# A change to a kernel

A Trainium2 kernel in raw Bass for eight cores. Each change is traced through the code before it is run; then its result is given, and at the end why.

## The inputs

From the reference program:

~~~python
D_MODEL = 2048
BATCH = 4
SEQ = 4096
DEPTH = 1
PLE_DIM = 256
D_FF = 4 * D_MODEL
EPS = 1e-6
GLA_HEADS = 4
GLA_KEY_W = D_MODEL // 4
GLA_VAL_W = D_MODEL // 2
GLA_DK = GLA_KEY_W // GLA_HEADS
GLA_DV = GLA_VAL_W // GLA_HEADS
GATE_RANK = 16
GATE_TAU = 16.0
CHUNK = 64
SB_W = D_MODEL // 2
SB_DH = 128
SB_HEADS = SB_W // SB_DH
SB_BLOCK = 128
IN_SPLITS = (GLA_KEY_W, GLA_KEY_W, GLA_VAL_W, GATE_RANK, GLA_VAL_W,
             SB_W, SB_W, SB_W, D_MODEL, D_MODEL)
IN_W = sum(IN_SPLITS)
kernel_name = "hybrid_gla_stickbreaking_gated_block"
def setup_inputs(seed: int = 0) -> dict:
    key = jax.random.key(seed)
    ks = jax.random.split(key, 20)
    def w(k, shape, fan_in):
        return jax.random.normal(k, shape, jnp.float32) * (fan_in ** -0.5)
    def gain(k, n):
        return 1.0 + 0.02 * jax.random.normal(k, (DEPTH, n), jnp.float32)
    return {
        "x": jax.random.normal(ks[0], (BATCH, SEQ, D_MODEL), jnp.float32),
        "p": jax.random.normal(ks[1], (DEPTH, BATCH, SEQ, PLE_DIM), jnp.float32),
        "norm_mix_pre": gain(ks[2], D_MODEL),
        "norm_mix_post": gain(ks[3], D_MODEL),
        "w_in": w(ks[4], (DEPTH, D_MODEL, IN_W), D_MODEL),
        "w_gate_up": w(ks[5], (DEPTH, GATE_RANK, GLA_KEY_W), GATE_RANK),
        "b_gate": 0.1 * jax.random.normal(ks[6], (DEPTH, GLA_KEY_W), jnp.float32),
        "gla_norm": gain(ks[7], GLA_DV),
        "w_branch_gla": w(ks[8], (DEPTH, GLA_VAL_W, D_MODEL), GLA_VAL_W),
        "w_branch_sb": w(ks[9], (DEPTH, SB_W, D_MODEL), SB_W),
        "w_out": w(ks[10], (DEPTH, D_MODEL, D_MODEL), D_MODEL),
        "norm_mlp_pre": gain(ks[11], D_MODEL),
        "norm_mlp_post": gain(ks[12], D_MODEL),
        "w_mlp_up": w(ks[13], (DEPTH, D_MODEL, D_FF), D_MODEL),
        "w_mlp_down": w(ks[14], (DEPTH, D_FF, D_MODEL), D_FF),
        "norm_ple": gain(ks[15], D_MODEL),
        "w_ple_gate": w(ks[16], (DEPTH, D_MODEL, D_MODEL), D_MODEL),
        "w_ple_proj": w(ks[17], (DEPTH, PLE_DIM, D_MODEL), PLE_DIM),
    }
~~~

## The kernel

This version passes the check below. Parts that the changes do not touch are left out, as marked.

~~~python
import numpy as np
import concourse.bass as bass
import concourse.mybir as mybir
from concourse.bass_utils import run_bass_kernel_spmd
from contextlib import ExitStack
from dataclasses import dataclass
F32 = mybir.dt.float32
BF16 = mybir.dt.bfloat16
AF = mybir.ActivationFunctionType
ALU = mybir.AluOpType
EPS = 1e-6
NSLOT = 5
SCALE = float(128 ** -0.5)
G_PRE, G_POST, G_MPRE, G_MPOST, G_PLE, G_GLA = 0, 16, 32, 48, 64, 80
NA = 24
class Marks:
    def __init__(self, nc, es, table):
        self.nc = nc
        self.es = es
        self.table = table
        self.made = {}
        self.handles = {}
        self.count = {}
    def handle(self, sem):
        if sem not in self.handles:
            self.handles[sem] = self.es.enter_context(self.nc.semaphore(sem))
        return self.handles[sem]
    def tick(self, sem, *events, by=1):
        self.count[sem] = self.count.get(sem, 0) + by
        for ev in events:
            self.made[ev] = (sem, self.count[sem])
        return self.handle(sem), by
    def at(self, *event):
        if self.table is None:
            return None, 0
        return self.table[event]
class Engine:
    def __init__(self, e, marks):
        self.e = e
        self.marks = marks
        self.seen = {}
    def wait_ge(self, sem, val):
        if sem is None or self.seen.get(sem, 0) >= val:
            return
        self.seen[sem] = val
        self.e.wait_ge(self.marks.handle(sem), val)
# ... lines 47 to 70 left out
    def __init__(self):
        self.uses = [0] * 8
        self.turn = [0] * 8
        self.n = 0
        self.held = set()
    def take(self, pool):
        b = min((b for b in pool if b not in self.held), key=lambda b: self.turn[b])
        self.uses[b] += 1
        self.touch(b)
        return b, self.uses[b]
    def touch(self, b):
        self.n += 1
        self.turn[b] = self.n
# ... lines 84 to 88 left out
    out, done, k = [], 0.0, 0
    resting = False
    for it in base:
# ... lines 92 to 113 left out
    for it in base:
# ... lines 115 to 130 left out
class Plan:
    def __init__(self):
        self.panels = []
        self.steps = []
        self.loads = []
        self.items = []
    def dense(self, kind, J, t, c, pans=(), q=0, atoms=4, u=16.0):
        x = Chunk(kind, J, t, c, pans=tuple(pans), q=q, atoms=atoms)
        return [Item("mm", u / atoms, J, t, c, a, x) for a in range(atoms)]
    def prep(self, J, t):
        return [Item("xprep", 0, J, t, f) for f in range(8)] + [Item("rstd_x", 6.0, J, t)]
    def two(self, kind, name, g, J, t, **kw):
        p = (name, g)
        return self.dense(kind, J, t, 2 * (g % 8 if name in ("up", "dn") else g), pans=(p,), **kw) + self.dense(kind, J, t, 2 * (g % 8 if name in ("up", "dn") else g) + 1, pans=(p,), **kw)
    def tm_half(self, kind, name, half, J, t):
        out = []
        for blk in range(4):
            out.extend(self.dense(kind, J, t, 4 * half + blk, pans=((name, 2 * half), (name, 2 * half + 1))))
        return out
    def proj_head(self, J, t):
        own = t == 1
        L = []
# ... lines 153 to 169 left out
    def proj_tail(self, J, t):
        L = []
        for g in range(4):
            L += self.two("sk", "sk", g, J, t)
        for half in range(2):
            L += self.tm_half("sv", "sv", half, J, t)
        if t == 1:
            for g in range(4):
                L += self.two("sq", "sq", g, J, t)
        return L
    def gla(self, J):
        L = []
        for m in range(8):
            if m % 2 == 1:
                ob = {}
                L.append(Item("gla_sc", 1.0, J, 1, m))
                for b2 in range(2):
                    L.append(Item("gla_o", 2.0, J, 1, m, b2, x=ob))
                L.append(Item("gla_ss", 2.0, J, 1, m, x=ob))
            for b2 in range(2):
                L.append(Item("gla_kv", 1.0, J, m % 2, m, b2))
        return L
    def att(self, J):
# ... lines 193 to 205 left out
        L = []
# ... lines 207 to 221 left out
    def norm(self, J, which, att):
        L = [Item("rstd", 4.0, J, which, 0, rest=True)]
        name = "up" if which == 0 else "pg"
        order = (2, 1, 3, 4) if att else (2, 1, 3, 4, 5)
        held = [Chunk(name, J, 1, n, pans=((name, n // 2),)) for n in range(len(order))]
        group = dict(order=order, held=held, sb=5 if att else 6)
        for c in range(16):
            L.append(Item("nchunk", len(held), J, which, c, x=group, rest=True))
            if c % 2 == 0 and c:
                L.append(Item("npair", 4.0, J, which, c // 2 - 1, x=group, rest=True))
        L.append(Item("npair", 4.0, J, which, 7, x=group, rest=True))
        L.append(Item("nrstd", 0, J, which, x=group, rest=True))
        return L, [Item("evac", 0, J, 1, x.c, x=x) for x in held]
    def dense_stage(self, J, att):
        L = []
        for fp in range(8):
# ... lines 238 to 242 left out
        for fp in range(8):
            L += self.two("out", "out", fp, J, 1)
        N, evacs = self.norm(J, 0, att)
        L += N + evacs
        h = len(evacs)
        for q in range(4):
            for fp in range(8):
                L += [i for i in self.two("up", "up", 8 * q + fp, J, 1, q=q) if q or i.c >= h]
            if q == 3:
                L.append(Item("hload", 0, J))
            for fp in range(8):
                L += self.two("dn", "dn", 8 * q + fp, J, 1, q=q)
        L.append(Item("hload2", 0, J))
        N, evacs = self.norm(J, 1, att)
        L += N
        h = len(evacs)
        tail = []
        for c in range(18):
            if c < h:
                tail.append(evacs[c])
            elif c < 16:
                tail += [it for it in self.two("pg", "pg", c // 2, J, 1) if it.c == c]
            if c >= 2:
                tail += self.dense("pp", J, 1, c - 2, atoms=1, u=2.0)
        return L, tail
    def order(self):
        A = [Item("setup")]
        A += self.prep(0, 0)[:8]
        for J in range(4):
            D = []
            if J >= 2:
                D, tail = self.dense_stage(J - 2, True)
                D += spread(tail, self.prep(J, 0), 0.0, 1.0)
            N = self.proj_head(J, 0) + self.proj_tail(J, 0)
            if J == 0:
                N = N[:4] + self.prep(0, 0)[8:] + N[4:]
            D += spread(N, self.prep(J, 1), 0.1, 0.95)
            if J >= 1:
                D = spread(D, pieces, 0.015 if J >= 2 else 0.0, 0.98)
            A += D
            A += self.proj_head(J, 1)
            T = spread(self.proj_tail(J, 1), self.gla(J), 0.0, 0.95)
            if J == 0:
                T = spread(T, self.prep(1, 0), 0.0, 0.95)
            first, pieces = self.att(J)
            A += T + first
            A.append(Item("decs", 0, J))
        D, tail = self.dense_stage(2, True)
        A += spread(D + tail, pieces, 0.015, 0.98)
        D, tail = self.dense_stage(3, False)
        A += D + tail
        self.items = with_middles(A)
    def place(self):
        B = Banks()
# ... lines 297 to 300 left out
        for n, it in enumerate(self.items):
# ... lines 302 to 333 left out
                it.bank = B.take((4 + it.a,))
            if it.op == "qk":
                x["z"] = B.take((3, 4, 5))
            if it.op == "av" and x["first"]:
                x["head"]["po"] = B.take((6 + gh % 2,))
                gh += 1
            if it.op in ("xprep", "hload"):
                it.bank = nx
                nx += 2 if it.op == "hload" else 1
            chunks = []
            if it.op == "mm" and it.a == 0:
                chunks = [x]
            if it.op == "nchunk" and it.c == 0:
# ... lines 347 to 366 left out
def build_once(table):
    nc = bass.Bass("TRN2", target_bir_lowering=False)
    def dram(name, shape, dt=F32, kind="ExternalInput"):
        return nc.dram_tensor(name, shape, dt, kind=kind).ap()
    xs = dram("xs", [8, 128, 8192])
    pp = dram("pp", [4, 128, 1024])
# ... lines 373 to 384 left out
    rbd = dram("rbd", [4, 128, 512], F32, "Internal")
# ... lines 386 to 388 left out
    items = plan.items
    with ExitStack() as es:
        e = es.enter_context
        M = Marks(nc, es, table)
        tick, at = M.tick, M.at
        pe, act, dve, pool, sp = (Engine(x, M) for x in (nc.tensor, nc.scalar, nc.vector, nc.gpsimd, nc.sync))
        def sb(name, shape, dt):
            return e(nc.sbuf_tensor(name, shape, dt))
        ring = [sb("ring%d" % i, [128, 4096], BF16) for i in range(NSLOT)]
        xst = [sb("xst%d" % i, [128, 1024], F32) for i in range(2)]
        rb = [sb("rb%d" % i, [128, 512], F32) for i in range(3)]
        acc = [sb("acc%d" % i, [128, 512], F32) for i in range(2)]
# ... lines 401 to 403 left out
        decs = sb("decs", [128, 9, 4], F32)
        gains = sb("gains_sb", [128, 96], F32)
# ... lines 406 to 420 left out
        def carve(area, off_kb, shape, dt):
            nel = int(np.prod(shape[1:]))
            nbytes = nel * (4 if dt == F32 else 2)
            lo = int(off_kb * 1024)
            assert lo + nbytes <= areas[area] * 1024
            v = raw[area][0:shape[0], lo // 2: (lo + nbytes) // 2]
            if dt == F32:
                v = v.bitcast(F32)
            if len(shape) == 3:
                v = v.rearrange("p (a b) -> p a b", a=shape[1])
            elif len(shape) == 4:
                v = v.rearrange("p (a b c) -> p a b c", a=shape[1], b=shape[2])
            return v
        S2 = ("S0", "S1")
        uO = [carve(s, 0, [128, 16, 512], BF16) for s in S2]
        oaT = [carve(s, 16, [128, 8, 512], BF16) for s in S2]
        qob = [carve(s, 24, [128, 8, 512], BF16) for s in S2]
        fT = [[carve(s, 2 * c, [128, 512], F32) for c in range(16)] for s in S2]
        fP = [[carve(s, 4 * c, [128, 1024], F32) for c in range(8)] for s in S2]
        st_ = [[carve(s, 24 + 2 * i, [128, 512], F32) for i in range(4)] for s in S2]
        xq = [[carve(s, 8 * i, [128, 2048], F32) for i in range(4)] for s in S2]
        uN = [carve("B", 0, [128, 16, 512], BF16), carve("S1", 16, [128, 16, 512], BF16)]
        gv = [carve("B", 16, [128, 4, 1024], BF16), carve("B", 0, [128, 4, 1024], BF16)]
        ktok = [carve("B", 24, [128, 4, 512], BF16), carve("B", 28, [128, 4, 512], BF16)]
        kiT = [carve("B", 28, [128, 4, 512], BF16), carve("B", 8, [128, 4, 512], BF16)]
        qdT = carve("B", 12, [128, 4, 512], BF16)
        sg = [carve("B", 2 * i, [128, 512], F32) for i in range(8)]
# ... lines 448 to 469 left out
        SPS = [carve("W", 6 + i, [128, 512], BF16) for i in range(2)]
        Ab = [carve("W", 8 + i, [128, 512], BF16) for i in range(2)]
        Kt = [carve("W", 10 + 4 * i, [128, 2, 512], BF16) for i in range(2)]
        Vt = [carve("W", 12 + 4 * i, [128, 2, 4, 128], BF16) for i in range(2)]
        ps = [e(nc.psum_tensor("ps%d" % i, [128, 512], F32)) for i in range(8)]
        def U(J, t):
            return uO[J % 2] if t else uN[J == 1]
        def rx(t):
            return rb[0] if t else rb[2]
        def hx(c, n):
            if c < 8:
                return hq[c // 4][:, (c % 4) * 512:(c % 4 + 1) * 512]
            if c < 12:
                k = c - 8
                return xst[(n + k // 2) % 2][:, (k % 2) * 512:(k % 2 + 1) * 512]
            return hq[2][:, (c - 12) * 512:(c - 11) * 512]
        hn = {it.J: it.bank for it in items if it.op == "hload"}
        def tensor_program():
            mm = nc.tensor.matmul
            def chunk_atom(x, a):
                b, k = x.bank
                bk = ps[b]
                if a == 0:
# ... lines 493 to 515 left out
                elif kind in ("brg", "brs"):
                    O = oaT[J % 2] if kind == "brg" else qob[J % 2]
# ... lines 518 to 560 left out
            for it in items:
# ... lines 562 to 655 left out
                elif it.op == "qk":
# ... lines 657 to 662 left out
                    Q = qob[J % 2]
# ... lines 664 to 694 left out
        def scalar_program():
            fn = nc.scalar.activation
            sqn = 0
            def square_acc(ac, first, src, *key, also=()):
                nonlocal sqn
                if first:
                    fn(out=ac[:], in_=src, func=AF.Square).then_inc(*tick("act_first_square", ("sq0",) + key))
                    return
                n = sqn
                sqn += 1
                if n >= 2:
                    act.wait_ge(*at("sqt_added", n - 2))
                fn(out=sqt[:, (n % 2) * 512:(n % 2 + 1) * 512], in_=src, func=AF.Square).then_inc(*tick("act_square", ("sqt", n), *also))
            def rstd(b, k, r, *key):
                act.wait_ge(*at("full", b, k))
                fn(out=r[:], in_=ps[b][:], func=AF.Ln, scale=1.0 / 2048, bias=EPS).then_inc(*tick("act_rstd_ln", ("free", b, k), ("rln",) + key))
                act.wait_ge(*at("rln", *key))
                fn(out=r[:], in_=r[:], func=AF.Exp, scale=-0.5).then_inc(*tick("act_rstd", ("r",) + key))
            def sigmoid_end(t, *key):
                act.wait_ge(*at("den", *key))
                fn(out=t[:], in_=t[:], func=AF.Ln).then_inc(*tick("act_sig_ln", ("sln",) + key))
                act.wait_ge(*at("sln", *key))
                fn(out=t[:], in_=t[:], func=AF.Exp, scale=-1.0).then_inc(*tick("act_sigmoid", ("sig",) + key))
            def chunk_out(x):
# ... lines 719 to 792 left out
                elif kind == "pg":
                    tt = pt[c % 4]
                    act.wait_ge(*at("gate_in", J, c))
                    fn(out=tt[:], in_=tt[:], func=AF.Exp, scale=-1.0).then_inc(*tick("act_sig_exp", ("ex", "pg", J, c)))
            for it in items:
                J, t, c, x = it.J, it.t, it.c, it.x
# ... lines 799 to 801 left out
                    s = 4 * ((c // 2) % 2) + 2 * (x.kind == "gb") + c % 2
                    tt = st_[J % 2][2 * (c % 2) + 1] if x.kind == "go" else pt[c % 4] if x.kind == "pg" else sg[s]
                    sigmoid_end(tt, x.kind, J, c)
                elif it.op == "xprep":
                    act.wait_ge(*at("xst", it.bank))
                    for i in range(2):
                        square_acc(acc[1], c == 0 and i == 0, xst[it.bank % 2][:, i * 512:(i + 1) * 512], J, t, "x", also=[("x_squared", it.bank)] if i else [])
                elif it.op == "rstd":
                    b, k = it.bank
                    act.wait_ge(*at("rb_stored", min(J + 1, 3)))
                    rstd(b, k, rb[0], "m", J, t)
                elif it.op == "rstd_x":
                    b, k = it.bank
                    if t == 0 and J:
                        act.wait_ge(*at("ks", J - 1, 0, 7))
                    if t and J >= 1:
                        act.wait_ge(*at("q", J - 1, 7))
# ... lines 819 to 822 left out
                    if J:
                        for cc in range(8):
                            act.wait_ge(*at("vs", J - 1, t, cc))
                    fn(out=rT[:, t, :], in_=ps[b][:, 0:4], func=AF.Ln, scale=1.0 / 2048, bias=EPS).then_inc(*tick("act_rstd_ln", ("free", b, k), ("rTln", J, t)))
                    act.wait_ge(*at("rTln", J, t))
                    fn(out=rT[:, t, :], in_=rT[:, t, :], func=AF.Exp, scale=-0.5).then_inc(*tick("act_rstd", ("rT", J, t)))
                elif it.op == "nchunk":
                    kind = "up" if t == 0 else "pg"
                    T = mT if t == 0 else fT[J % 2]
# ... lines 832 to 883 left out
        def vector_program():
            V = nc.vector
            sqn = 0
            accn = {0: None, 1: None}
            def square_add(ai, first, *key):
                nonlocal sqn
                if first:
                    accn[ai] = ("sq0",) + key
                    return None
                n = sqn
                sqn += 1
                dve.wait_ge(*at("sqt", n))
                dve.wait_ge(*at(*accn[ai]))
                ev = ("sqt_added", n)
                accn[ai] = ev
                return V.tensor_tensor(out=acc[ai][:], in0=acc[ai][:], in1=sqt[:, (n % 2) * 512:(n % 2 + 1) * 512], op=ALU.add), ev
            def sigmoid_mid(t, *key):
                dve.wait_ge(*at("ex", *key))
                V.tensor_scalar(out=t[:], in0=t[:], scalar1=1e18, scalar2=1.0, op0=ALU.min, op1=ALU.add).then_inc(*tick("dve_sig_den", ("den",) + key))
            def chunk_out(x):
# ... lines 904 to 925 left out
                    V.tensor_tensor(out=st_[J % 2][2 * (c % 2)][:], in0=bk[:], in1=rx(1)[:], op=ALU.mult).then_inc(*tick("dve_scaled", ("scaled", "go", J, c), ("free", b, k)))
# ... lines 927 to 932 left out
                elif kind == "gk":
# ... lines 934 to 937 left out
                    dve.wait_ge(*at("enb_r", J, t, c))
                    V.tensor_tensor(out=kiT[t][:, c, :], in0=bk[:], in1=enb[c % 2][:], op=ALU.mult).then_inc(*tick("dve_ki", ("ki", J, t, c), ("free", b, k)))
                elif kind == "gq":
                    dve.wait_ge(*at("full", b, k))
                    dve.wait_ge(*at("eb_r", J, c))
                    V.scalar_tensor_tensor(out=qdT[:, c, :], in0=bk[:], scalar=SCALE, in1=eb[c % 2][:], op0=ALU.mult, op1=ALU.mult).then_inc(*tick("dve_qd", ("qd", J, c), ("free", b, k)))
                elif kind == "ktr":
                    dve.wait_ge(*at("full", b, k))
                    V.tensor_copy(out=ktok[t][:, c, :], in_=bk[:].bitcast(BF16)[:, 0:512]).then_inc(*tick("dve_kt", ("kt", J, t, c), ("free", b, k)))
                elif kind == "sk":
                    dve.wait_ge(*at("full", b, k))
                    V.tensor_tensor(out=kst[:, c, :], in0=bk[:], in1=rx(t)[:], op=ALU.mult).then_inc(*tick("dve_k", ("free", b, k), ("ks", J, t, c)))
                elif kind == "sv" and not x.alt:
                    dve.wait_ge(*at("full", b, k))
                    V.tensor_scalar(out=vst[:, (c // 4) * 4:(c // 4) * 4 + 4, c % 4, :], in0=bk[:].rearrange("p (h d) -> p h d", h=4), scalar1=rT[:, t, c % 4:c % 4 + 1], scalar2=None, op0=ALU.mult).then_inc(*tick("dve_v", ("free", b, k), ("vs", J, t, c)))
                elif kind == "sq":
                    dve.wait_ge(*at("full", b, k))
                    V.scalar_tensor_tensor(out=qob[J % 2][:, c, :], in0=bk[:], scalar=SCALE, in1=rx(1)[:], op0=ALU.mult, op1=ALU.mult).then_inc(*tick("dve_q", ("free", b, k), ("q", J, c)))
                elif kind in ("ga", "gb"):
                    fp, i = c // 2, c % 2
                    dve.wait_ge(*at("full", b, k))
                    dve.wait_ge(*at("gate_rms", J))
                    if c >= 4:
                        dve.wait_ge(*at("y", J, c - 4))
                    V.tensor_tensor(out=sg[4 * (fp % 2) + 2 * (kind == "gb") + i][:], in0=bk[:], in1=rb[1][:], op=ALU.mult).then_inc(*tick("dve_scaled", ("scaled", kind, J, c), ("free", b, k)))
                elif kind in ("brg", "brs"):
                    fp, i = c // 2, c % 2
                    gate = "ga" if kind == "brg" else "gb"
                    tt = sg[4 * (fp % 2) + 2 * (kind == "brs") + i]
                    dve.wait_ge(*at("full", b, k))
                    dve.wait_ge(*at("sig", gate, J, c))
                    V.tensor_tensor(out=tt[:], in0=bk[:], in1=tt[:], op=ALU.mult).then_inc(*tick("dve_gated", ("gated", gate, J, c), ("free", b, k)))
                elif kind == "out":
                    dve.wait_ge(*at("full", b, k))
# ... lines 972 to 975 left out
                elif kind == "up":
# ... lines 977 to 981 left out
                    else:
                        dve.wait_ge(*at("h1_stored", J, 12 + n))
                    V.scalar_tensor_tensor(out=rt[n % 4][:], in0=bk[:], scalar=0.0, in1=rb[1][:], op0=ALU.max, op1=ALU.mult).then_inc(*tick("dve_relu", ("relu", J, n), ("free", b, k)))
                elif kind == "dn":
                    F = fT[J % 2][c]
# ... lines 987 to 1011 left out
            for it in items:
                J, t, c, x = it.J, it.t, it.c, it.x
                if it.op == "setup":
# ... lines 1015 to 1019 left out
                    V.memset(Tst[:], 0.0)
                    V.memset(decs[:], 1.0).then_inc(*tick("dve_setup", ("onesf",)))
                elif it.op == "mm" and it.a == x.atoms - 1 or it.op == "evac":
                    chunk_out(x)
# ... lines 1024 to 1027 left out
                elif it.op == "end":
                    if J and c == 0:
                        dve.wait_ge(*at("ob", J - 1, 7))
                    dve.wait_ge(*at("sig", "go", J, c))
                    V.tensor_tensor(out=silu_g[:, c, :], in0=st_[J % 2][2 * (c % 2)][:], in1=st_[J % 2][2 * (c % 2) + 1][:], op=ALU.mult).then_inc(*tick("dve_silu", ("silu", J, c)))
                elif it.op == "xprep":
                    dve.wait_ge(*at("xst", it.bank))
                    dve.wait_ge(*at("gains"))
                    for i in range(2):
                        cc = 2 * c + i
                        if t and J >= 2:
                            dve.wait_ge(*at("y_stored", J - 2, cc // 2))
                        V.tensor_scalar(out=U(J, t)[:, cc, :], in0=xst[it.bank % 2][:, i * 512:(i + 1) * 512], scalar1=gains[:, G_PRE + cc:G_PRE + cc + 1], scalar2=None,
                                        op0=ALU.mult).then_inc(*tick("dve_u", ("u", J, t, cc)))
                    for i in range(2):
                        got = square_add(1, c == 0 and i == 0, J, t, "x")
                        if got:
                            got[0].then_inc(*tick("dve_square_added", got[1], *([("sumsq_x", J, t)] if c == 7 and i else [])))
                elif it.op == "nchunk":
                    T = mT[c] if t == 0 else fT[J % 2][c]
# ... lines 1048 to 1054 left out
                    dve.wait_ge(*at("r", "m", J, t))
                    V.scalar_tensor_tensor(out=T[:], in0=T[:], scalar=gains[:, gi + c:gi + c + 1], in1=rb[0][:], op0=ALU.mult, op1=ALU.mult).then_inc(*tick("dve_normed", ("hn", J, t, c)))
                    dve.wait_ge(*at("hn", J, t, c))
                    done = [("h", J, t, c)]
                    if t and c in (9, 11):
                        done.append(("xst_free", hn[J] + (c - 9) // 2))
                    V.tensor_tensor(out=T[:], in0=T[:], in1=add, op=ALU.add).then_inc(*tick("dve_residual", *done))
                elif it.op == "npair":
                    dve.wait_ge(*at("psq", J, t, c))
# ... lines 1064 to 1126 left out
        def gpsimd_program():
            G = nc.gpsimd
            issued = 0
            def panel_load():
                nonlocal issued
                p = issued
                issued += 1
                if p >= NSLOT:
                    pool.wait_ge(*at("panel_done", p - NSLOT))
                name, i = plan.panels[p]
                G.dma_start(out=ring[p % NSLOT][:], in_=wd[name][i]).then_inc(*tick("ring%d_loaded" % (p % NSLOT), ("panel", p), by=16))
            for it in items:
                J, t, c, x = it.J, it.t, it.c, it.x
                if it.op == "setup":
                    G.dma_start(out=wglr[:], in_=w_glr).then_inc(*tick("wglr_loaded", ("wglr",), by=16))
                    while issued < NSLOT:
                        panel_load()
                    for buf, lo, ev in ((idb, 0, "idb"), (negM, 128, "negM"), (negUb, 256, "negU"), (maskC, 512, "maskC")):
                        G.dma_start(out=buf[:], in_=consts_d[:, lo:lo + 128]).then_inc(*tick(ev + "_loaded", (ev,), by=16))
                elif it.op == "mm" and it.a == x.atoms - 1 or it.op == "evac":
                    if x.kind == "brs":
                        fp, i = x.c // 2, x.c % 2
                        s = 4 * (fp % 2) + i
                        pool.wait_ge(*at("gated", "ga", J, x.c))
                        pool.wait_ge(*at("gated", "gb", J, x.c))
                        if x.c == 0:
                            for h in range(8):
                                pool.wait_ge(*at("k_stored", last_proj(J)[0], last_proj(J)[1], h))
                            for half in range(2):
                                pool.wait_ge(*at("v_stored", last_proj(J)[0], last_proj(J)[1], half))
                        G.tensor_tensor(out=yT[:, x.c, :], in0=sg[s][:], in1=sg[s + 2][:], op=ALU.add).then_inc(*tick("pool_y", ("y", J, x.c)))
                    if x.kind == "pp":
                        pool.wait_ge(*at("embedded", J, x.c))
                        pool.wait_ge(*at("h", J, 1, x.c))
                        G.tensor_tensor(out=fT[J % 2][x.c][:], in0=fT[J % 2][x.c][:], in1=pt[x.c % 4][:], op=ALU.add).then_inc(*tick("pool_y_added", ("y_added", J, x.c)))
                    for _ in x.ends:
                        if issued < len(plan.panels):
                            panel_load()
                elif it.op == "hload2":
                    if J:
                        pool.wait_ge(*at("embedded", J - 1, 15))
                    G.dma_start(out=pT[:], in_=pp[J]).then_inc(*tick("pT_loaded", ("pT", J), by=16))
                elif it.op == "nchunk" and t == 1 and c == 3:
                    pool.wait_ge(*at("h", J, 1, 3))
                    G.dma_start(out=wpp[:], in_=w_pp).then_inc(*tick("wpp_loaded", ("wpp", J), by=16))
                elif it.op == "uu" and x["first"]:
                    if x["h"] < 2:
                        pool.wait_ge(*at("gla_end", J))
                    if x["h"] >= 2:
                        pool.wait_ge(*at("head_end", J, x["h"] - 2))
                    G.memset(SPS[x["h"] % 2][:], 0.0).then_inc(*tick("pool_suffix_zero", ("SPS_zero", J, x["h"])))
        def last_proj(J):
            return (min(J + 1, 3), 1)
        xsrc = {}
        xtile = {it.bank: (it.J, it.t, 2 * it.c + 1) for it in items if it.op == "xprep"}
        for it in items:
            if it.op == "xprep":
                xsrc[it.bank] = (xs[2 * it.J + it.t, :, it.c * 1024:(it.c + 1) * 1024], None)
            elif it.op == "hload":
                for k in range(2):
                    xsrc[it.bank + k] = (h1d[:, (4 + k) * 1024:(5 + k) * 1024], (it.J, 8 + 2 * k))
        def sync_program():
            S = nc.sync
            issued = 0
            def xst_load():
                nonlocal issued
                n = issued
                issued += 1
                src, h1 = xsrc[n]
                if n >= 2 and xsrc[n - 2][1] is None:
                    sp.wait_ge(*at("x_squared", n - 2))
                    sp.wait_ge(*at("u", *xtile[n - 2]))
                elif n >= 2:
                    sp.wait_ge(*at("xst_free", n - 2))
                done = [("xst", n)]
                if h1:
                    for i in range(2):
                        sp.wait_ge(*at("h1_stored", h1[0], h1[1] + i))
                        done.append(("hx", h1[0], h1[1] + i))
                S.dma_start(out=xst[n % 2][:], in_=src).then_inc(*tick("xst%d_loaded" % (n % 2), *done, by=16))
            def gate_rms_load(J):
                sp.wait_ge(*at("rb_stored", J))
                if J:
                    sp.wait_ge(*at("gate_in", J - 1, 15))
                S.dma_start(out=rb[1][:], in_=rbd[J]).then_inc(*tick("gate_rms_loaded", ("gate_rms", J), by=16))
            for it in items:
                J, t, c, x = it.J, it.t, it.c, it.x
                if it.op == "setup":
                    xst_load()
                    xst_load()
                    for buf, src, ev in ((gains, gains_d, "gains"), (triN, consts_d[:, 384:512], "triN"), (wg1sb, wg1, "wg1")):
                        S.dma_start(out=buf[:], in_=src).then_inc(*tick(ev + "_loaded", (ev,), by=16))
                elif it.op == "rstd_x" and t == 1:
                    sp.wait_ge(*at("r", "x", J, 1))
                    S.dma_start(out=rbd[J], in_=rb[0][:]).then_inc(*tick("rb_stored", ("rb_stored", J), by=16))
                elif it.op == "decs":
                    if J >= 1:
                        gate_rms_load(J - 1)
                elif it.op == "xprep":
                    if issued < len(xsrc) and xsrc[issued][1] is None:
                        xst_load()
                elif it.op == "mm" and it.a == x.atoms - 1 or it.op == "evac":
                    k = x.kind
                    if k == "sk":
                        sp.wait_ge(*at("ks", J, t, x.c))
                        S.dma_start(out=kcache[J, x.c, :, t, :], in_=kst[:, x.c, :]).then_inc(*tick("kst%d_stored" % x.c, ("k_stored", J, t, x.c), by=16))
                    if k == "sv" and x.c % 4 == 3:
                        half = x.c // 4
                        for blk in range(4):
                            sp.wait_ge(*at("vs", J, t, 4 * half + blk))
                        S.dma_start(out=vcache[J, 4 * half:4 * half + 4, :, t, :, :].rearrange("h p b d -> p h (b d)"),
                                    in_=vst[:, 4 * half:4 * half + 4, :, :].rearrange("p h b d -> p h (b d)")).then_inc(*tick("vst%d_stored" % half, ("v_stored", J, t, half), by=16))
                    if k == "pp":
                        sp.wait_ge(*at("y_added", J, x.c))
                        S.dma_start(out=y[J, :, x.c * 512:(x.c + 1) * 512], in_=fT[J % 2][x.c][:]).then_inc(*tick("y%d_stored" % x.c, ("y_stored", J, x.c), by=16))
                    if k == "pg" and x.c == 15 and J == 2:
                        gate_rms_load(3)
                elif it.op == "kvload":
                    lJ, h, Jk = plan.loads[c]
                    if h == 0 and Jk == lJ:
                        sp.wait_ge(*at("gla_end", J))
                    if c >= 2:
                        sp.wait_ge(*at("KV_used", c - 2))
                    for tt in range(2):
                        sp.wait_ge(*at("k_stored", Jk, tt, h))
                        sp.wait_ge(*at("v_stored", Jk, tt, h // 4))
                    S.dma_start(out=Kt[c % 2], in_=kcache[Jk, h]).then_inc(*tick("K%d_loaded" % (c % 2), ("K", c), by=16))
                    S.dma_start(out=Vt[c % 2], in_=vcache[Jk, h]).then_inc(*tick("V%d_loaded" % (c % 2), ("V", c), by=16))
                elif it.op == "xqload":
                    for cc in range(14, 16):
                        sp.wait_ge(*at("gated", "gb", J, cc))
                    for i in range(4):
                        S.dma_start(out=xq[J % 2][i][:], in_=xs[2 * J + 1, :, i * 2048:(i + 1) * 2048]).then_inc(*tick("xq%d_loaded" % i, ("xq", J, i), by=16))
                elif it.op == "nchunk" and t == 1 and c in (9, 11):
                    if issued < len(xsrc) and xsrc[issued][1] is None:
                        xst_load()
                elif it.op == "nchunk" and t == 0:
                    sp.wait_ge(*at("h", J, 0, c))
                    S.dma_start(out=h1d[:, c * 512:(c + 1) * 512], in_=mT[c][:]).then_inc(*tick("h1_%d_stored" % c, ("h1_stored", J, c), by=16))
                elif it.op == "hload":
                    sp.wait_ge(*at("a", J, 3, 15))
                    for i in range(2):
                        for cc in range(4 * i, 4 * i + 4):
                            sp.wait_ge(*at("h1_stored", J, cc))
                        S.dma_start(out=hq[i][:], in_=h1d[:, i * 2048:(i + 1) * 2048]).then_inc(*tick("hq%d_loaded" % i, *[("hx", J, cc) for cc in range(4 * i, 4 * i + 4)], by=16))
                    xst_load()
                    xst_load()
                elif it.op == "hload2":
                    sp.wait_ge(*at("dn_read", J, 3))
                    for cc in range(12, 16):
                        sp.wait_ge(*at("h1_stored", J, cc))
                    S.dma_start(out=hq[2][:], in_=h1d[:, 6144:8192]).then_inc(*tick("hq2_loaded", *[("hx", J, cc) for cc in range(12, 16)], by=16))
            for c in range(16):
                sp.wait_ge(*at("y_stored", 3, c))
        tensor_program()
        scalar_program()
# ... lines 1283 to 1286 left out
def build():
    made = build_once(None)[1]
    return build_once(made)[0]
def _fm(W):
    K, N = W.shape
    return np.ascontiguousarray(W.reshape(K // 128, 128, N // 256, 256).transpose(2, 1, 0, 3).reshape(N // 256, 128, (K // 128) * 256))
def _tm(W):
    K, N = W.shape
    return np.ascontiguousarray(W.reshape(2, 8, 128, N // 512, 512).transpose(3, 0, 2, 1, 4).reshape(2 * (N // 512), 128, 4096))
# ... lines 1296 to 1315 left out
    gains = np.zeros((128, 96), np.float32)
# ... lines 1317 to 1329 left out
def _tokens(xb, c):
    blocks = xb.reshape(32, 128, -1)
    if c == 0:
        blocks = np.concatenate([np.zeros_like(blocks[:1]), blocks[:31]], 0)
    return blocks.reshape(4, 4, 2, 128, -1)
def _featmajor(t):
    return t.T.reshape(-1, 128, 512).transpose(1, 0, 2).reshape(128, -1)
def prep_core(inp, b, c):
    x = np.asarray(inp["x"], dtype=np.float32)
    p = np.asarray(inp["p"], dtype=np.float32)
    xb = _tokens(x[b], c)
    pb = _tokens(p[0, b], c)
    xs = np.stack([_featmajor(xb[j, :, t].reshape(512, 2048)) for j in range(4) for t in range(2)], 0)
    pp = np.stack([_featmajor(pb[j, :, 1].reshape(512, 256)) for j in range(4)], 0)
    return {"xs": np.ascontiguousarray(xs), "pp": np.ascontiguousarray(pp)}
_CACHE = {}
# ... lines 1346 to 1365 left out
~~~

## The check

Each version is built for the chip and then run in the instruction-level simulator with its race detector on. The run must end, and the outputs must be finite and agree with the reference within bounds. A version can fail by a data race, a semaphore race, a deadlock, NaN or inf, wrong values, a read of memory that it has not written, or a refusal by the build. The simulator fills memory that was never written with NaN and refuses most reads of bytes that still belong to an earlier tile.

## Change 1, to the kernel above

~~~diff
--- before.py
+++ after.py
@@ -248,22 +248,32 @@
         for q in range(4):
             for fp in range(8):
                 L += [i for i in self.two("up", "up", 8 * q + fp, J, 1, q=q) if q or i.c >= h]
-            if q == 3:
-                L.append(Item("hload", 0, J))
+                if q == 3 and fp == 3:
+                    L.append(Item("hload", 0, J))
             for fp in range(8):
+                if q == 3 and 1 <= fp <= 3:
+                    L.append(Item("hload", 0, J, a=fp))
                 L += self.two("dn", "dn", 8 * q + fp, J, 1, q=q)
         L.append(Item("hload2", 0, J))
         N, evacs = self.norm(J, 1, att)
         L += N
         h = len(evacs)
         tail = []
-        for c in range(18):
-            if c < h:
-                tail.append(evacs[c])
-            elif c < 16:
-                tail += [it for it in self.two("pg", "pg", c // 2, J, 1) if it.c == c]
-            if c >= 2:
-                tail += self.dense("pp", J, 1, c - 2, atoms=1, u=2.0)
+        tail += evacs[:4]
+        done = 0
+        for c in range(h, 16):
+            chunk = [it for it in self.two("pg", "pg", c // 2, J, 1) if it.c == c]
+            if c == h:
+                tail += chunk[:3]
+            while done < (2 if c == h else 0):
+                tail += self.dense("pp", J, 1, done, atoms=1, u=2.0)
+                done += 1
+            tail += evacs[4:] + chunk[3:] if c == h else chunk
+            while done <= c - (3 if c == h else 2):
+                tail += self.dense("pp", J, 1, done, atoms=1, u=2.0)
+                done += 1
+        for c in range(done, 16):
+            tail += self.dense("pp", J, 1, c, atoms=1, u=2.0)
         return L, tail
     def order(self):
         A = [Item("setup")]
@@ -337,7 +347,7 @@
             if it.op == "av" and x["first"]:
                 x["head"]["po"] = B.take((6 + gh % 2,))
                 gh += 1
-            if it.op in ("xprep", "hload"):
+            if it.op == "xprep" or it.op == "hload" and it.a == 0:
                 it.bank = nx
                 nx += 2 if it.op == "hload" else 1
             chunks = []
@@ -438,6 +448,7 @@
         fT = [[carve(s, 2 * c, [128, 512], F32) for c in range(16)] for s in S2]
         fP = [[carve(s, 4 * c, [128, 1024], F32) for c in range(8)] for s in S2]
         st_ = [[carve(s, 24 + 2 * i, [128, 512], F32) for i in range(4)] for s in S2]
+        x0 = [carve("S1", 4 * i, [128, 1024], F32) for i in range(8)]
         xq = [[carve(s, 8 * i, [128, 2048], F32) for i in range(4)] for s in S2]
         uN = [carve("B", 0, [128, 16, 512], BF16), carve("S1", 16, [128, 16, 512], BF16)]
         gv = [carve("B", 16, [128, 4, 1024], BF16), carve("B", 0, [128, 4, 1024], BF16)]
@@ -476,6 +487,10 @@
             return uO[J % 2] if t else uN[J == 1]
         def rx(t):
             return rb[0] if t else rb[2]
+        def rg(J):
+            return rb[2] if J == 3 else rb[1]
+        def xin(n):
+            return x0[n] if n < 8 else xst[n % 2]
         def hx(c, n):
             if c < 8:
                 return hq[c // 4][:, (c % 4) * 512:(c % 4 + 1) * 512]
@@ -483,7 +498,7 @@
                 k = c - 8
                 return xst[(n + k // 2) % 2][:, (k % 2) * 512:(k % 2 + 1) * 512]
             return hq[2][:, (c - 12) * 512:(c - 11) * 512]
-        hn = {it.J: it.bank for it in items if it.op == "hload"}
+        hn = {it.J: it.bank for it in items if it.op == "hload" and it.a == 0}
         def tensor_program():
             mm = nc.tensor.matmul
             def chunk_atom(x, a):
@@ -805,7 +820,7 @@
                 elif it.op == "xprep":
                     act.wait_ge(*at("xst", it.bank))
                     for i in range(2):
-                        square_acc(acc[1], c == 0 and i == 0, xst[it.bank % 2][:, i * 512:(i + 1) * 512], J, t, "x", also=[("x_squared", it.bank)] if i else [])
+                        square_acc(acc[1], c == 0 and i == 0, xin(it.bank)[:, i * 512:(i + 1) * 512], J, t, "x", also=[("x_squared", it.bank)] if i else [])
                 elif it.op == "rstd":
                     b, k = it.bank
                     act.wait_ge(*at("rb_stored", min(J + 1, 3)))
@@ -959,7 +974,7 @@
                     dve.wait_ge(*at("gate_rms", J))
                     if c >= 4:
                         dve.wait_ge(*at("y", J, c - 4))
-                    V.tensor_tensor(out=sg[4 * (fp % 2) + 2 * (kind == "gb") + i][:], in0=bk[:], in1=rb[1][:], op=ALU.mult).then_inc(*tick("dve_scaled", ("scaled", kind, J, c), ("free", b, k)))
+                    V.tensor_tensor(out=sg[4 * (fp % 2) + 2 * (kind == "gb") + i][:], in0=bk[:], in1=rg(J)[:], op=ALU.mult).then_inc(*tick("dve_scaled", ("scaled", kind, J, c), ("free", b, k)))
                 elif kind in ("brg", "brs"):
                     fp, i = c // 2, c % 2
                     gate = "ga" if kind == "brg" else "gb"
@@ -1037,7 +1052,7 @@
                         cc = 2 * c + i
                         if t and J >= 2:
                             dve.wait_ge(*at("y_stored", J - 2, cc // 2))
-                        V.tensor_scalar(out=U(J, t)[:, cc, :], in0=xst[it.bank % 2][:, i * 512:(i + 1) * 512], scalar1=gains[:, G_PRE + cc:G_PRE + cc + 1], scalar2=None,
+                        V.tensor_scalar(out=U(J, t)[:, cc, :], in0=xin(it.bank)[:, i * 512:(i + 1) * 512], scalar1=gains[:, G_PRE + cc:G_PRE + cc + 1], scalar2=None,
                                         op0=ALU.mult).then_inc(*tick("dve_u", ("u", J, t, cc)))
                     for i in range(2):
                         got = square_add(1, c == 0 and i == 0, J, t, "x")
@@ -1139,6 +1154,7 @@
                 J, t, c, x = it.J, it.t, it.c, it.x
                 if it.op == "setup":
                     G.dma_start(out=wglr[:], in_=w_glr).then_inc(*tick("wglr_loaded", ("wglr",), by=16))
+                    pool.wait_ge(*at("xst", 4))
                     while issued < NSLOT:
                         panel_load()
                     for buf, lo, ev in ((idb, 0, "idb"), (negM, 128, "negM"), (negUb, 256, "negU"), (maskC, 512, "maskC")):
@@ -1182,7 +1198,7 @@
         for it in items:
             if it.op == "xprep":
                 xsrc[it.bank] = (xs[2 * it.J + it.t, :, it.c * 1024:(it.c + 1) * 1024], None)
-            elif it.op == "hload":
+            elif it.op == "hload" and it.a == 0:
                 for k in range(2):
                     xsrc[it.bank + k] = (h1d[:, (4 + k) * 1024:(5 + k) * 1024], (it.J, 8 + 2 * k))
         def sync_program():
@@ -1193,36 +1209,38 @@
                 n = issued
                 issued += 1
                 src, h1 = xsrc[n]
-                if n >= 2 and xsrc[n - 2][1] is None:
+                if n >= 10 and xsrc[n - 2][1] is None:
                     sp.wait_ge(*at("x_squared", n - 2))
                     sp.wait_ge(*at("u", *xtile[n - 2]))
-                elif n >= 2:
+                elif n >= 10:
                     sp.wait_ge(*at("xst_free", n - 2))
                 done = [("xst", n)]
                 if h1:
                     for i in range(2):
                         sp.wait_ge(*at("h1_stored", h1[0], h1[1] + i))
                         done.append(("hx", h1[0], h1[1] + i))
-                S.dma_start(out=xst[n % 2][:], in_=src).then_inc(*tick("xst%d_loaded" % (n % 2), *done, by=16))
+                S.dma_start(out=xin(n)[:], in_=src).then_inc(*tick("x0_%d_loaded" % n if n < 8 else "xst%d_loaded" % (n % 2), *done, by=16))
             def gate_rms_load(J):
                 sp.wait_ge(*at("rb_stored", J))
-                if J:
+                if 0 < J < 3:
                     sp.wait_ge(*at("gate_in", J - 1, 15))
-                S.dma_start(out=rb[1][:], in_=rbd[J]).then_inc(*tick("gate_rms_loaded", ("gate_rms", J), by=16))
+                if J == 3:
+                    for cc in range(8):
+                        sp.wait_ge(*at("ks", 3, 0, cc))
+                S.dma_start(out=rg(J)[:], in_=rbd[J]).then_inc(*tick("gate_rms_loaded", ("gate_rms", J), by=16))
             for it in items:
                 J, t, c, x = it.J, it.t, it.c, it.x
                 if it.op == "setup":
-                    xst_load()
-                    xst_load()
+                    for n in range(8):
+                        xst_load()
                     for buf, src, ev in ((gains, gains_d, "gains"), (triN, consts_d[:, 384:512], "triN"), (wg1sb, wg1, "wg1")):
                         S.dma_start(out=buf[:], in_=src).then_inc(*tick(ev + "_loaded", (ev,), by=16))
                 elif it.op == "rstd_x" and t == 1:
                     sp.wait_ge(*at("r", "x", J, 1))
                     S.dma_start(out=rbd[J], in_=rb[0][:]).then_inc(*tick("rb_stored", ("rb_stored", J), by=16))
-                elif it.op == "decs":
-                    if J >= 1:
+                    if J:
                         gate_rms_load(J - 1)
-                elif it.op == "xprep":
+                elif it.op == "xprep" and (J or t or c >= 6):
                     if issued < len(xsrc) and xsrc[issued][1] is None:
                         xst_load()
                 elif it.op == "mm" and it.a == x.atoms - 1 or it.op == "evac":
@@ -1239,7 +1257,7 @@
                     if k == "pp":
                         sp.wait_ge(*at("y_added", J, x.c))
                         S.dma_start(out=y[J, :, x.c * 512:(x.c + 1) * 512], in_=fT[J % 2][x.c][:]).then_inc(*tick("y%d_stored" % x.c, ("y_stored", J, x.c), by=16))
-                    if k == "pg" and x.c == 15 and J == 2:
+                    if k == "sv" and x.c == 7 and J == 3 and t:
                         gate_rms_load(3)
                 elif it.op == "kvload":
                     lJ, h, Jk = plan.loads[c]
@@ -1264,13 +1282,17 @@
                     sp.wait_ge(*at("h", J, 0, c))
                     S.dma_start(out=h1d[:, c * 512:(c + 1) * 512], in_=mT[c][:]).then_inc(*tick("h1_%d_stored" % c, ("h1_stored", J, c), by=16))
                 elif it.op == "hload":
-                    sp.wait_ge(*at("a", J, 3, 15))
-                    for i in range(2):
+                    i = it.a
+                    if i >= 2:
+                        xst_load()
+                    else:
+                        if i == 0:
+                            sp.wait_ge(*at("dn_read", J, 2))
+                        else:
+                            sp.wait_ge(*at("a", J, 3, 15))
                         for cc in range(4 * i, 4 * i + 4):
                             sp.wait_ge(*at("h1_stored", J, cc))
                         S.dma_start(out=hq[i][:], in_=h1d[:, i * 2048:(i + 1) * 2048]).then_inc(*tick("hq%d_loaded" % i, *[("hx", J, cc) for cc in range(4 * i, 4 * i + 4)], by=16))
-                    xst_load()
-                    xst_load()
                 elif it.op == "hload2":
                     sp.wait_ge(*at("dn_read", J, 3))
                     for cc in range(12, 16):
~~~

### Trace

1. Hunks in order.
- `dense_stage`: one `hload` becomes four (a=0 after up q=3 fp=3; a=1,2,3 before dn q=3 fp=1,2,3). The tail interleaves `pg`, `evac` and `pp` differently.
- `place`: only `hload` with a=0 takes two `xst` numbers.
- `x0`: eight [128,1024] F32 views of S1 at 4*i KiB.
- `rg(J)`: `rb[2]` for J=3, else `rb[1]`. `xin(n)`: `x0[n]` for n<8, else `xst[n%2]`. `hn` and `xsrc` are filtered to a=0.
- ACT and DVE `xprep` read `xin`. DVE `ga`/`gb` read `rg(J)`.
- Pool waits for `("xst", 4)` before the first panels.
- `xst_load`: threshold 10 in place of 2, and new semaphores `x0_0_loaded` to `x0_7_loaded`.
- `gate_rms_load`: moved from `decs` to `rstd_x` t=1; J=3 moved from pg 15 of J=2 to `sv` c=7 of J=3, t=1, with other waits.
- SP setup issues eight loads; `xprep` triggers are skipped for the first six.
- SP `hload` is split by `it.a`, and a=0 waits on `dn_read J,2`.

2. x0 space. The last view covers 28 to 32 KiB of S1. `fT` already carves 2*15 to 32 KiB there, so the assert holds.

3. Load numbering. `A += self.prep(0, 0)[:8]` gives banks 0..7 to (0,0) c=0..7. Setup issues n=0..7 to distinct buffers on distinct semaphores. Trip c=6 issues n=8 into xst[0], trip c=7 issues n=9 into xst[1]; both are fresh buffers. (0,1) c=0 is bank 8 and issues n=10, which waits `x_squared 8` and `u` of bank 8. The lead of two is as before, and each xst semaphore has one load in flight.

4. Is S1 overwritten while x0 is read? `U(1,0)` is `uN[1]`, S1 16 to 32 KiB, written by DVE in J=0's tail. ACT's reads of x0 end in `sqt n` or `sq0`, and DVE waits for both in `square_add` (`dve.wait_ge(*at("sqt", n))`). DVE's own reads of x0 come earlier in its FIFO, and its waits on `sqt_added` follow them. J=0's other printed views with J%2 use S0, and `U(0,0)` is in B. The views in left-out lines 448 to 469 cannot be checked; projections need every `u` first, so their results follow those DVE reads.

5. The Pool wait. `at("xst", 4)` is (`x0_4_loaded`, 16). SP issues that load at setup with no wait in front: n=4 is below 10 and `h1` is None. There is no cycle.

6. Split hload numbering. Each dense stage's a=0 takes nx and nx+1; a=2 and a=3 each call `xst_load` once. Could an xprep load come between? `prep(J, 0)` is spread only into `tail`, after all four hloads, and `prep(J, 1)` comes later. Attention pieces issue no xst loads. So `issued` meets nx, then nx+1. For the last stage n-2 is an h1 load, and `xst_free` from nchunk c=9 and 11 of the earlier stage covers it.

7. hq[0] earlier. It now waits `dn_read J,2` where it waited `a J,3,15`. The carve of hq and the `dn_read` tick are in left-out lines, so its overlap is undecided. The wait itself cannot hang on item order, since dn q=2 precedes up q=3.

8. Tail order with h=4: evacs 0..3, pg4 atoms 0..2, pp0, pp1, pg4's last atom, then pg5, pp2, pp3, and so on. pg4 reuses `pt[0]`, and pp0 precedes its evacuation; pg5 reuses `pt[1]` after pp1; pg6 reuses `pt[2]` after pp2. With h=5: evacs 0..3, pg5 atoms 0..2, pp0, pp1, evac 4, pg5's last atom, pp2, then pg6, pp3, pp4. Evac 4 needs `pt[0]`, after pp0. The final loop adds what is left up to pp15. The bank choice across the open pg chunk lies in left-out lines of `place`.

9. rb[1] for J=0..2. gate_rms(0) issues at rstd_x(1,1), gate_rms(1) at rstd_x(2,1), after the tail of dense_stage(0), with `gate_in 0,15` waited. gate_rms(2) issues at rstd_x(3,1) after dense_stage(1), with `gate_in 1,15` waited. The last printed reader chain of rb[1] is covered for J=1 and 2.

10. rb[2] for J=3. `rx(0)` is rb[2]; its J=3 readers end with `ks 3,0,0..7`, and the load waits for all eight. No later `rstd_x` with t=0 exists. The data write to rb[2] is ordered after the printed readers.

11. The semaphore of those loads. All four use
`tick("gate_rms_loaded", ("gate_rms", J), by=16)`, giving 16, 32, 48, 64. Are loads 2 and 3 ever in flight together? Load 2 is issued at rstd_x(3,1), inside `spread(N, self.prep(J, 1), 0.1, 0.95)` of the J=3 pass. Load 3 is issued at `sv` c=7 of proj_tail(3,1), before dense_stage(2) begins. SP's waits ahead of load 3 inside the function are `rb_stored 3` and `ks 3,0,cc`.

12. Does any wait between prove load 2 complete? `rb_stored 3` counts another DMA, issued before load 2. `ks` comes from DVE evacuations of t=0, which consume rx(0), not rb[1]. The `vs` waits at the same `sv` item concern vst. The printed consumer of gate_rms(2) is `dve.wait_ge(*at("gate_rms", J))` in `ga`/`gb` of J=2, in dense_stage(2), later in DVE's order than every evacuation of proj_tail(3,1). So load 3's increments have no path from load 2's completion.

13. The old order closed this: load 3 waited `if J: sp.wait_ge(*at("gate_in", J - 1, 15))`, and gate_in(2,15) follows DVE's wait for 48 in J=2's gates. `if 0 < J < 3` removed that wait for J=3. Loads 0 to 1 and 1 to 2 still have it.

14. Does the shared SP queue order the two completions? The Trainium skill's page "DMA: Bandwidth & Descriptors" says completion is not FIFO per issuing engine, and that two DMAs in flight on one semaphore let a wait pass before the earlier has landed, because the later one's engines fill the count. Here DVE's wait for 48 can be met by a mix of load 2's and load 3's increments. In time load 2 has a long head start, so the values would probably still be right; the ordering is nevertheless missing on every schedule.

15. Remaining places. Eight new semaphores are few against the 256 on the core, of which some are reserved, though the total cannot be formed. The operands of `xin` and `rg` are F32 SBUF views on ACT and DVE, of the same shape as before.

16. Weighing. The numbering, x0 reuse, rb[2] reuse and pt order close on printed lines; hq[0] and the bank choice rest on left-out ones. The certain fault is `gate_rms_loaded`: two unordered increments of 16 with a wait at 48 that either can help satisfy. The race detector is expected to report it as a semaphore race once load 3 joins load 2 in the J=3 projections, or at the J=2 gates that wait for 48.

Verdict before the run: it fails with a semaphore race (chance of passing: 10 in 100).

### Result

The version passed the check. It also gave the right result on a Trainium2 chip.

## Why change 1 passed

A near version deadlocked:

~~~text
DeadlockException: Deadlock detected!
simulate(): machine quiescent with 5 timeline(s) still parked — deadlock:
  Core 0: DVE waits for PL, PL waits for DVE.
  Core 0: DVE is stuck at I-38543 (EventSemaphore, just before kernel.py:1017): pool_y_added (Sem232) is 0 and must be >= 1. PL I-44909 (TensorTensor, kernel.py:1173) would add 1, but comes 1 instruction after I-44908, where PL is stuck; 63 more instructions would add to it.
[cut]
~~~

From that version to this one:

~~~diff
--- before.py
+++ after.py
@@ -260,11 +260,15 @@
         h = len(evacs)
         tail = []
+        tail += evacs[:4]
         done = 0
-        for c in range(19):
-            if c < h:
-                tail.append(evacs[c])
-            elif c < 16:
-                tail += [it for it in self.two("pg", "pg", c // 2, J, 1) if it.c == c]
-            while c >= h and done < min(c - 2, 2 * (c - h) + 2, 16):
+        for c in range(h, 16):
+            chunk = [it for it in self.two("pg", "pg", c // 2, J, 1) if it.c == c]
+            if c == h:
+                tail += chunk[:3]
+            while done < (2 if c == h else 0):
+                tail += self.dense("pp", J, 1, done, atoms=1, u=2.0)
+                done += 1
+            tail += evacs[4:] + chunk[3:] if c == h else chunk
+            while done <= c - (3 if c == h else 2):
                 tail += self.dense("pp", J, 1, done, atoms=1, u=2.0)
                 done += 1
~~~

The near version broke in the new tail order. `tt = pt[c % 4]` gives pg 4 the same buffer as pg 0. That buffer is free only after Pool's pp 0 add, which ticks `pool_y_added`.

In the near version, with h=4, c=4 emits all of pg 4 and only then `min(2, 2)`, so pp 0 and pp 1. `chunk_out` runs at the last atom. DVE therefore stops at pg 4 waiting for `pool_y_added` to be >= 1, ahead of its own pp 0 work. Pool's TensorTensor first waits `at("embedded", J, x.c)`. Its other wait, on `h`, was already met by a later value when Pool waited for `("h", J, 1, 3)`, so the parked wait is the one on `embedded`. The message's `PL waits for DVE` shows that DVE must still make that event, in work behind pg 4. The message shows that cycle: the count is 0, and I-44909 comes one instruction after Pool's parked I-44908. With 63 more, it is the first of the 64 adds (4 stages of 16), so stage 0, where h=4.

The passing version puts `chunk[:3]`, then pp 0 and pp 1, then `evacs[4:] + chunk[3:]`. Both pt[0] and pt[1] are thus requested after their release. With h=5 the same line holds back evac 4.

Later trips keep the order: for h=4, pp 4 follows pg 6 and precedes pg 8. The rule comes from the code and the message: on in-order engines, a reuse must come after the work that releases the buffer.

The trace in hindsight. Steps 11 to 14 produced the wrong forecast. They rightly saw that `if 0 < J < 3` drops the `gate_in` wait for load 3. Steps 12 and 14 then turned the lack of a printed path from load 2's completion into no path at all, missing "on every schedule", although parts of the kernel are left out. Step 16 called that "the certain fault" and expected a report, while step 14 itself granted load 2 a long head start. The run reported no race, and nothing printed shows whether another wait or the detector's handling of one SP queue accounts for it.

The skill page on DMA does say that two loads in flight on one semaphore can mix, so the page and the clean run remain unreconciled. The right result on the chip does not prove the order.

Step 8 listed the tail order correctly and its pt order was right, but passed over it quickly. It did not spell out the DVE and Pool cycle that `pt[c % 4]`, `("embedded", J, x.c)` and the held-back `chunk[3:]` show. That was the place where the near version broke.

To carry over. When a change reorders work over rotating buffers, check for each reuse that the work releasing the buffer comes earlier in the waiting engine's own order. Where a dropped wait leaves two DMAs on one semaphore and parts of the kernel are left out, report a possible mix rather than a certain failure.
